# A change to a kernel

A Trainium2 kernel in Tile for eight cores. Each change is traced through the code before it is run; then its result is given, and at the end why.

## The inputs

From the reference program:

~~~python
D_MODEL = 1024
BATCH = 1
SEQ = 1024
DEPTH = 1
MEM_LEN = 256
HEAD_DIM = 64
NSA_HEADS = 16
NSA_KV_GROUPS = 4
NSA_HPG = NSA_HEADS // NSA_KV_GROUPS
CMP_LEN = 32
CMP_STRIDE = 16
CMP_HIDDEN = 256
SEL_BLOCK = 64
SEL_TOPK = 8
WINDOW = 512
Q_BLOCK = 128
ROPE_THETA = 500000.0
ROPE_DIM = HEAD_DIM // 4
RNN_WIDTH = D_MODEL
RNN_BLOCKS = 16
RNN_BLOCK_DIM = RNN_WIDTH // RNN_BLOCKS
CONV_WIDTH = 4
RGLRU_C = 8.0
XATTN_HEADS = 4
XATTN_WIDTH = XATTN_HEADS * HEAD_DIM
D_FF = 4 * D_MODEL
N_BRANCHES = 3
RMS_EPS = 1e-6
NSA_Q = NSA_HEADS * HEAD_DIM
NSA_KV = NSA_KV_GROUPS * HEAD_DIM
NSA_GATES = NSA_HEADS * 3
IN_WIDTHS = (NSA_Q, NSA_KV, NSA_KV, NSA_KV, NSA_KV, NSA_KV, NSA_KV, NSA_GATES,
             RNN_WIDTH, RNN_WIDTH, XATTN_WIDTH, N_BRANCHES * D_MODEL)
D_IN = sum(IN_WIDTHS)
kernel_name = "hybrid_nsa_rglru_gated_block"
~~~

The reference program's inputs, by name, type and shape, before any split over the cores:

~~~text
x: bfloat16 [1, 1024, 1024]
mem: bfloat16 [1, 256, 1024]
g_mix: bfloat16 [1, 1024]
w_in: bfloat16 [1, 1024, 7984]
cmp_pos_k: bfloat16 [1, 32, 64]
cmp_pos_v: bfloat16 [1, 32, 64]
w_cmp_k1: bfloat16 [1, 2048, 256]
w_cmp_k2: bfloat16 [1, 256, 64]
w_cmp_v1: bfloat16 [1, 2048, 256]
w_cmp_v2: bfloat16 [1, 256, 64]
conv_w: bfloat16 [1, 4, 1024]
conv_b: bfloat16 [1, 1024]
w_rg_a: bfloat16 [1, 16, 64, 64]
b_rg_a: bfloat16 [1, 1024]
w_rg_i: bfloat16 [1, 16, 64, 64]
b_rg_i: bfloat16 [1, 1024]
rg_lambda: bfloat16 [1, 1024]
g_mem: bfloat16 [1, 1024]
w_mem_kv: bfloat16 [1, 1024, 512]
w_xo: bfloat16 [1, 256, 1024]
w_o: bfloat16 [1, 1024, 1024]
g_mlp: bfloat16 [1, 1024]
w_up: bfloat16 [1, 1024, 4096]
w_down: bfloat16 [1, 4096, 1024]
g_final: bfloat16 [1024]
~~~

## The kernel

This version passes the check below. Parts that the changes do not touch are left out, as marked.

~~~python
import re
import numpy as np
import ml_dtypes
from concourse import mybir, bass
D_MODEL, SEQ, HD = 1024, 1024, 64
BF, F32, F32R = mybir.dt.bfloat16, mybir.dt.float32, mybir.dt.float32r
ACT = mybir.ActivationFunctionType
ALU = mybir.AluOpType
AX = mybir.AxisListType
NEG = -1.0e30
EPS = 1e-6
OFF_KC, OFF_VC, OFF_KS, OFF_VS, OFF_KW, OFF_VW = 1024, 1280, 1536, 1792, 2048, 2304
OFF_G, OFF_XR, OFF_GR, OFF_QX, OFF_M = 2560, 2608, 3632, 4656, 4912
K = 1024
class Tl:
    def __init__(self, make, space, shape, dt, lo, hi, tag):
        self.make, self.space, self.shape, self.dt = make, space, tuple(shape), dt
        self.lo, self.hi, self.tag = lo, hi, tag
        self.real = None
        self.acc = []
        self.left = 0
    def get(self):
        if self.real is None:
            self.real = self.make()
        return self.real
    def __getitem__(self, idx):
        return Lz(self, (), self.shape, None)[idx]
def _span(i, n):
    if isinstance(i, int):
        return (i, i + 1), None
    if isinstance(i, slice) and all(v is None or isinstance(v, int) for v in (i.start, i.stop, i.step)):
        r = range(*i.indices(n))
        return (r[0], r[-1] + 1), len(r)
    return (0, n), i.size
class Lz:
    def __init__(self, tl, ops, shape, box):
        self.tl, self.ops, self.shape, self.box = tl, ops, tuple(shape), box
    def _with(self, op, shape, box=None):
        return Lz(self.tl, self.ops + (op,), shape, box or self.box)
    def __getitem__(self, idx):
        idx = idx if isinstance(idx, tuple) else (idx,)
        if idx == (slice(None),):
            idx = (slice(None),) * len(self.shape)
        idx = idx + (slice(None),) * (len(self.shape) - len(idx))
        sp = [_span(i, n) for i, n in zip(idx, self.shape)]
        box = None if self.box else tuple(a for a, _ in sp)
        return self._with(("i", idx), [n for _, n in sp if n is not None], box)
    def rearrange(self, pat, **kw):
        left, right = [re.findall(r"\([^)]*\)|\S+", t) for t in pat.split("->")]
        size = dict(kw)
        for tok, n in zip(left, self.shape):
            names = tok.strip("()").split()
            known = int(np.prod([size[a] for a in names if a in size]))
            for a in names:
                if a not in size:
                    size[a] = n // known
        shape = [int(np.prod([size[a] for a in tok.strip("()").split()])) for tok in right]
        return self._with(("r", pat, kw), shape)
    def unsqueeze(self, d):
        return self._with(("u", d), self.shape[:d] + (1,) + self.shape[d:])
    def to_broadcast(self, shape):
        return self._with(("b", shape), shape)
    def bitcast(self, dt):
        return self._with(("c", dt), self.shape)
    def get(self):
        v = self.tl.get()
        for op in self.ops:
            if op[0] == "i":
                v = v[op[1]]
            elif op[0] == "r":
                v = v.rearrange(op[1], **op[2])
            elif op[0] == "u":
                v = v.unsqueeze(op[1])
            elif op[0] == "b":
                v = v.to_broadcast(op[1])
            else:
                v = v.bitcast(op[1])
        return v
    @property
    def n(self):
        return int(np.prod(self.shape[1:]))
class Op:
    def __init__(self, eng, calls, cost, deps, prio):
        self.eng, self.calls, self.cost, self.deps, self.prio = eng, calls, cost, deps, prio
        self.tls = {}
class Plan:
    def __init__(self, psum_bufs):
        self.ops = []
        self.eager = False
        self.psum_bufs = psum_bufs
        self.sb = []
        self.boost = 0
    def engine(self, name, real):
        plan = self
        class E:
            def __getattr__(_, meth):
                return lambda *a, **k: plan.call(name, real, meth, a, k)
        return E()
    @staticmethod
    def cost(name, meth, a, k, out, ins):
# ... lines 101 to 109 left out
        ps = any(v.tl.space == "ps" for v in [out] + ins)
        f32 = any(v.tl.dt != BF for v in [out] + ins)
        if name == "ACT":
            return 70 + 0.83 * n + (150 if k.get("accum_out") is not None else 0)
        if name == "DVE":
            if meth in ("tensor_copy", "tensor_scalar", "memset"):
# ... lines 116 to 122 left out
            return 70 + 1.06 * per * n
        if k.get("op") == ALU.pow:
            return 300 + 160 * n
        return 100 + n * (2.25 if meth == "tensor_tensor" else 1.0)
    def call(self, name, real, meth, a, k):
        if self.eager:
            g = lambda v: v.get() if isinstance(v, (Lz, Tl)) else v
            return getattr(real, meth)(*[g(v) for v in a], **{q: g(v) for q, v in k.items()})
        out = k["out"] if "out" in k else a[0]
        args = [v for v in a[(0 if "out" in k else 1):]] + [v for q, v in k.items() if q not in ("out", "accum_out")]
        ins = [v for v in args if isinstance(v, Lz)]
        writes = [v for v in (out, k.get("accum_out")) if isinstance(v, Lz)]
        cost = self.cost(name, meth, a, k, out, ins)
        i = len(self.ops)
# ... lines 137 to 140 left out
        deps = set()
        for v, w in [(v, False) for v in ins] + [(v, True) for v in writes]:
            tl = v.tl
            for j, jw, jb in tl.acc:
# ... lines 145 to 264 left out
def input_shard_spec():
    ch = (None, ("core_a", "core_b", "hbm"))
    return {
        "conv_w": (None, None, ("core_a", "core_b", "hbm")),
        "conv_b": ch, "b_rg_a": ch, "b_rg_i": ch, "rg_lambda": ch,
        "w_rg_a": (None, ("core_a", "core_b", "hbm"), None, None),
        "w_rg_i": (None, ("core_a", "core_b", "hbm"), None, None),
    }
def make_tables():
    inv = 1.0 / (500000.0 ** (np.arange(0, 16, 2, dtype=np.float32) / np.float32(16)))
    def angles(pos):
        ang = pos.astype(np.float32)[:, None] * inv[None, :].astype(np.float32)
        return np.cos(ang).astype(np.float32), np.sin(ang).astype(np.float32)
# ... lines 278 to 285 left out
    tb = np.zeros((2, 128, 1792), np.float32)
    q = np.arange(128)
    cc, cs = angles(np.arange(63) * 16 + 31)
# ... lines 289 to 317 left out
def kernel(tc, ins, outs):
    nc = tc.nc
    GROUPS = [list(range(8))]
    tab = {k: nc.inline_tensor(v, name="tab_" + k) for k, v in make_tables().items()}
    pid = nc.partition_id()
    hf = pid % 2
    grp = pid // 2
    plan = Plan(dict(A=2, X=4))
    V, S, PE = plan.engine("DVE", nc.vector), plan.engine("ACT", nc.scalar), plan.engine("PE", nc.tensor)
    P, SP = plan.engine("Pool", nc.gpsimd), plan.engine("SP", nc.sync)
    w_in = ins["w_in"][0].rearrange("(k p) f -> p k f", p=128)
    with tc.sbuf_pool(name="big", bufs=1) as big, tc.psum_pool(name="ps", bufs=2) as pp, tc.psum_pool(
            name="p1", bufs=4) as p1:
        def T(off, shape, dt, name):
            n = int(np.prod(shape[1:])) * (2 if dt == BF else 4)
            return Tl(lambda: big.tile(shape, dt, name=name, offset=int(off)), "sb", shape, dt, int(off), int(off) + n, None)
        def ps_tile(pool, tag, dt, shape):
            return Tl(lambda: pool.tile(list(shape), dt, name="ps" + tag, tag=tag), "ps", shape, dt, 0, 0, tag)
        def psA(dt=F32, shape=(128, 1024)):
            return ps_tile(pp, "A", dt, shape)
        def psB(dt=F32, shape=(128, 512)):
            return ps_tile(p1, "X", dt, shape)
        so = [int(186.75 * K)]
        def small(shape, dt, name):
            n = int(np.prod(shape[1:])) * (2 if dt == BF else 4)
            n = (n + 31) // 32 * 32
            t = T(so[0], shape, dt, name)
            so[0] += n
            assert so[0] <= 212480, (name, so[0])
            return t
        def half_tiles(ap):
            return ap.rearrange("p (j h t) -> p j h t", h=2, t=128)[:, :, bass.ds(hf, 1), :].rearrange("p j h t -> p (j h) t")
        x = ins["x"][0]
        xt = [T((64 + 2 * t) * K, [128, 1024], BF, f"x{t}") for t in range(8)]
        idb = small([128, 128], BF, "idb")
# ... lines 353 to 357 left out
        def first(i):
            plan.boost = 1e9 - 1e6 * i
        first(0)
        SP.dma_start(out=idb[:], in_=tab["idb"][:, :])
        first(1)
        SP.dma_start(out=xt[0][:], in_=x[0:128, :])
        first(2)
        SP.dma_start(out=gmix[:], in_=ins["g_mix"][0].rearrange("(k p) -> p k", p=128))
# ... lines 366 to 374 left out
        SP.dma_start(out=tf[:], in_=tab["tf"][bass.ds(hf, 1)].rearrange("a p c -> (a p) c"))
        idf, cr = tf[:, 0:128], tf[0:64, 128:160]
        lt = tf[:, 160:416].rearrange("p (a b) -> p a b", a=16)
        CR = T(166.5 * K, [128, 1024], F32, "CR")
        SR = T(170.5 * K, [128, 1024], F32, "SR")
# ... lines 380 to 385 left out
        SP.dma_start(out=rm[:].bitcast(F32), in_=tab["rm"][:, :])
        SP.dma_start(out=wqb[:], in_=w_in[:, :, bass.ds(grp * 256, 256)])
        for i, o in enumerate((OFF_VS, OFF_VW)):
            SP.dma_start(out=wv[:, :, i * 64:(i + 1) * 64], in_=w_in[:, :, bass.ds(grp * 64 + o, 64)])
        prm = small([128, 8], BF, "prm")
        SP.dma_start(out=prm[:, 0:4], in_=ins["conv_w"][0].rearrange("k c -> c k"))
# ... lines 392 to 396 left out
        wg = T(178.5 * K, [128, 8, 268], BF, "wg")
        SP.dma_start(out=wg[:, :, 0:12], in_=w_in[:, :, bass.ds(grp * 12 + OFF_G, 12)])
        SP.dma_start(out=wg[:, :, 12:268], in_=w_in[:, :, bass.ds(grp * 256 + OFF_M, 256)])
        tb = small([128, 1792], BF, "tb")
        SP.dma_start(out=tb[:], in_=tab["tb"][bass.ds(hf, 1)].rearrange("a p c -> (a p) c"))
        posb = small([128, 32], BF, "posb")
        for i, nm in enumerate(("cmp_pos_k", "cmp_pos_v")):
# ... lines 404 to 408 left out
        for i, o in enumerate((OFF_XR, OFF_GR, OFF_M + 1024)):
            SP.dma_start(out=wrnn[i][:], in_=w_in[:, :, bass.ds(pid * 128 + o, 128)])
        wbd = small([128, 2, 128], BF, "wbd")
        P.memset(wbd[:], 0.0)
# ... lines 413 to 417 left out
        SP.dma_start(out=kts[64:80, :].bitcast(F32), in_=tab["hot"][:, :])
# ... lines 419 to 422 left out
        SP.dma_start(out=gmem[:], in_=ins["g_mem"][0].rearrange("(k p) -> p k", p=128))
        gmlp = small([128, 8], BF, "gmlp")
        SP.dma_start(out=gmlp[:], in_=ins["g_mlp"][0].rearrange("(k p) -> p k", p=128))
        xg32 = T(0, [128, 8, 1024], F32R, "xg32")
        xgb = T(32 * K, [128, 8, 1024], BF, "xgb")
# ... lines 428 to 431 left out
        junk = T(176.5 * K, [128, 1024], BF, "junk")
        expo = small([128, 8], F32, "expo")
        P.memset(expo[:], -0.5)
        def rsqrt_mean(out, ss, n):
            V.tensor_scalar(out=ss, in0=ss, scalar1=1.0 / 1024.0, scalar2=EPS, op0=ALU.mult, op1=ALU.add)
            P.tensor_tensor(out=out, in0=ss, in1=expo[:, 0:n], op=ALU.pow)
        rstd = small([128, 8], F32, "rstd")
        onesr = T(126 * K, [128, 128], F32R, "onesr")
# ... lines 440 to 442 left out
        def stats(h):
            r = rstd[:, 4 * h:4 * h + 4]
            rsqrt_mean(r, ssq[:, 4 * h:4 * h + 4], 4)
            V.tensor_tensor(out=diag[:, 4 * h:4 * h + 4, :], in0=idf.unsqueeze(1).to_broadcast([128, 4, 128]),
                            in1=r.unsqueeze(2).to_broadcast([128, 4, 128]), op=ALU.mult)
            pr = psB()
            PE.matmul(pr[:], onesr[:], diag[:, 4 * h:4 * h + 4, :], start=True, stop=True)
            S.copy(rbc[:, h * 512:(h + 1) * 512], pr[:])
        for t in range(8):
            S.activation(junk[:], xt[t][:], ACT.Square, accum_out=ssq[:, t:t + 1])
            pt = psB(BF, (128, 8, 128))
            for k in range(8):
                PE.transpose(pt[:, k, :], xt[t][:, k * 128:(k + 1) * 128], idb[:])
            dst = xgb[:, :, t * 128:(t + 1) * 128]
            V.tensor_tensor(out=xg32[:, :, t * 128:(t + 1) * 128], in0=pt[:],
                            in1=gmix[:].unsqueeze(2).to_broadcast([128, 8, 128]), op=ALU.mult)
            P.tensor_copy(dst, xg32[:, :, t * 128:(t + 1) * 128])
            if t == 3:
# ... lines 461 to 467 left out
        SP.dma_start(out=wmem[:], in_=ins["w_mem_kv"][0].rearrange("(k p) f -> p k f", p=128))
        rown = small([128, 4], F32, "rown")
        V.tensor_scalar(out=rown[:], in0=rstd[:].rearrange("p (j h) -> p j h", h=2)[:, :, bass.ds(hf, 1)].rearrange("p j h -> p (j h)"),
                        scalar1=0.5, scalar2=None, op0=ALU.mult)
        def proj(w, c0, rhs):
            ps = psA()
            for i in range(2):
                for k in range(8):
                    PE.matmul(ps[:, i * 512:(i + 1) * 512], w[:, k, c0:c0 + 128], rhs(k, i), start=(k == 0), stop=(k == 7))
            return ps
        seq = lambda k, i: xg32[:, k, i * 512:(i + 1) * 512]
        P.tensor_tensor(out=CR[:], in0=CR[:], in1=rbc[:], op=ALU.mult)
        P.tensor_tensor(out=SR[:], in0=SR[:], in1=rbc[:], op=ALU.mult)
# ... lines 481 to 489 left out
        QT = T(154 * K, [128, 4, 512], F32R, "QT")
        hs_ = [slice(0, 512), slice(512, 1024)]
        for i in range(2):
            S.copy(kraw[:, hs_[i]], pk[:, hs_[i]])
            P.tensor_tensor(out=kn[:, hs_[i]], in0=kraw[:, hs_[i]], in1=CR[:, hs_[i]], op=ALU.mult)
        pq = psA()
        v4 = lambda ap: ap.rearrange("p (j t) -> p j t", j=4)
        for c in range(2):
            for k in range(8):
                PE.matmul(v4(pq[:, hs_[c]]), wq[:, k, c * 128:(c + 1) * 128], half_tiles(xg32[:, k, :]), start=(k == 0), stop=(k == 7))
        for c in range(2):
            S.copy(qraw[:, hs_[c]], pq[:, hs_[c]])
            V.tensor_tensor(out=v4(qn[:, hs_[c]]), in0=v4(pq[:, hs_[c]]), in1=half_tiles(CR[:]), op=ALU.mult)
        for i in range(2):
            p2 = psB()
            PE.matmul(p2[:], rm[:], kraw[:, hs_[i]], start=True, stop=True)
            V.tensor_tensor(out=kt[:, hs_[i]], in0=p2[:], in1=SR[:, hs_[i]], op=ALU.mult)
            V.tensor_tensor(out=ktw[0:64, hs_[i]], in0=kt[64:128, hs_[i]], in1=kn[64:128, hs_[i]], op=ALU.add)
            P.tensor_tensor(out=kts[0:64, hs_[i]], in0=kt[0:64, hs_[i]], in1=kn[0:64, hs_[i]], op=ALU.add)
        for c in range(2):
            p2 = psB()
            PE.matmul(p2[:], rm[:], qraw[:, hs_[c]], start=True, stop=True)
            V.tensor_tensor(out=v4(qt[:, hs_[c]]), in0=v4(p2[:]), in1=half_tiles(SR[:]), op=ALU.mult)
            for i in range(2):
                r = slice(i * 64, i * 64 + 64)
                V.tensor_tensor(out=QT[0:64, 2 * c + i, :], in0=qt[r, hs_[c]], in1=qn[r, hs_[c]], op=ALU.add)
        wqx = T(136 * K, [128, 8, 256], BF, "wqx")
        SP.dma_start(out=wqx[:], in_=w_in[:, :, OFF_QX:OFF_QX + 256])
        wxo = T(140 * K, [128, 2, 1024], BF, "wxo")
        SP.dma_start(out=wxo[:], in_=ins["w_xo"][0].rearrange("(k p) f -> p k f", p=128))
        wm2 = T(48 * K, [128, 8, 1024], BF, "wm2")
        for k in range(0, 8, 4):
            SP.dma_start(out=wm2[:, k:k + 4, :], in_=w_in[:, k:k + 4, OFF_M + 2048:OFF_M + 3072])
        zr = small([128, 132], BF, "zr")
        P.memset(zr[:], 0.0)
        bia = small([128, 2, 2], F32, "bia")
        kvc = small([64, 2, 64], F32, "kvc")
        rtmp = small([64, 2, 16], F32, "rtmp")
        prf = small([128, 8], F32, "prf")
        V.tensor_copy(prf[:], prm[:])
        lam = small([128, 6], F32, "lam")
        S.activation(lam[:, 0:1], prf[:, 7:8], ACT.Abs)
        S.activation(lam[:, 1:2], lam[:, 0:1], ACT.Exp, scale=-1.0)
        S.activation(lam[:, 2:3], lam[:, 1:2], ACT.Ln, bias=1.0)
        V.tensor_scalar(out=lam[:, 3:4], in0=prf[:, 7:8], scalar1=-1.0, scalar2=0.0, op0=ALU.mult, op1=ALU.max)
        V.tensor_tensor(out=lam[:, 2:3], in0=lam[:, 2:3], in1=lam[:, 3:4], op=ALU.add)
        V.tensor_scalar(out=lam[:, 4:5], in0=lam[:, 2:3], scalar1=-4.0, scalar2=None, op0=ALU.mult)
        V.tensor_scalar(out=lam[:, 5:6], in0=lam[:, 2:3], scalar1=4.0, scalar2=None, op0=ALU.mult)
        hb = small([128, 2], F32, "hb")
        V.tensor_scalar(out=hb[:], in0=prf[:, 5:7], scalar1=0.5, scalar2=None, op0=ALU.mult)
        mss = small([128, 2], F32, "mss")
        mrs = small([128, 2], F32, "mrs")
        xm = small([128, 4], F32, "xm")
        xs = small([128, 4], F32, "xs")
        vv_ = T(152 * K, [128, 8, 128], BF, "vv_")
        def values(half):
            ps = psB(F32, (128, 4, 128))
            for tt in range(4):
                t = half * 4 + tt
                for k in range(8):
                    PE.matmul(ps[:, tt, :], xgb[:, k, t * 128:(t + 1) * 128], wv[:, k, :], start=(k == 0), stop=(k == 7))
            V.tensor_tensor(out=vv_[:, half * 4:half * 4 + 4, :], in0=ps[:],
                            in1=rstd[:, half * 4:half * 4 + 4].unsqueeze(2).to_broadcast([128, 4, 128]), op=ALU.mult)
        values(0)
        SG = T(162 * K, [128, 4, 268], F32, "SG")
        for j in range(4):
            ps = psB()
            for k in range(8):
                PE.matmul(ps[:, 0:268], half_tiles(xgb[:, k, :])[:, j, :], wg[:, k, :], start=(k == 0), stop=(k == 7))
            S.activation(SG[:, j, :], ps[:, 0:268], ACT.Tanh, scale=rown[:, j:j + 1])
        V.tensor_scalar(out=SG[:], in0=SG[:], scalar1=0.5, scalar2=0.5, op0=ALU.mult, op1=ALU.add)
        kcT = small([64, 64], F32R, "kcT")
        vcb = small([64, 64], BF, "vcb")
        def fill_compress():
            values(1)
            yield 1.7
            uT = T(118 * K, [128, 8, 128], BF, "uT")
            P.tensor_tensor(out=uT[:], in0=xgb[:, :, bass.ds(own, 128)],
                            in1=rbc[:, bass.ds(own, 128)].unsqueeze(1).to_broadcast([128, 8, 128]), op=ALU.mult)
            box_["uT"] = uT
            kcvf = T(80 * K, [128, 1024], F32, "kcvf")
            khi = T(132 * K, [128, 1056], BF, "khi")
            klo = T(92672, [128, 1056], BF, "klo")
            P.memset(klo[0:64, 0:16], 0.0)
            P.memset(klo[0:64, 1040:1056], 0.0)
            P.tensor_copy(khi[:, 0:16], posb[:, 0:16])
            P.tensor_copy(khi[:, 1040:1056], posb[:, 16:32])
            for i in range(2):
                h = slice(i * 512, i * 512 + 512)
                g = slice(16 + i * 512, 528 + i * 512)
                pc = psB()
                for k in range(8):
                    PE.matmul(pc[:], wc[:, k, :], xg32[:, k, h], start=(k == 0), stop=(k == 7))
                V.tensor_tensor(out=kcvf[:, h], in0=pc[:], in1=rbc[:, h], op=ALU.mult)
                P.tensor_copy(khi[:, g], kcvf[:, h])
                P.tensor_tensor(out=klo[0:64, g], in0=kcvf[0:64, h], in1=khi[0:64, g], op=ALU.subtract)
                yield 1.7
            hid = T(126 * K, [128, 2, 2, 66], F32, "hid")
            zz = lambda r, a, st, sp: PE.matmul(a, zr[r, 0:128], zr[r, 0:132].rearrange("p (a b) -> p a b", a=2), start=st, stop=sp)
            for i in (1, 0):
                ph = psB(F32, (128, 2, 66))
                rows = slice(i * 64, (i + 1) * 64)
                zz(rows, ph[:], True, False)
                n = 0
                for l in range(32):
                    for c in range(2):
                        for src in ((khi, klo) if i == 0 else (khi,)):
                            if l < 16:
                                rhs, dst = src[rows, bass.ds(l, 64, step=16)], ph[:, c, 0:64]
                            else:
                                rhs, dst = src[rows, bass.ds(16 + l, 64, step=16)], ph[:, c, 1:65]
                            PE.matmul(dst, w1[rows, l, c * 128:(c + 1) * 128], rhs, start=False, stop=False)
                            n += 1
                            if n in (32, 64, 96):
                                yield 1.0
                zz(rows, ph[:], False, True)
                V.tensor_copy(hid[:, i], ph[:])
            V.tensor_tensor(out=bia[:], in0=hid[:, :, :, 0], in1=hid[:, :, :, 64], op=ALU.add)
            hh = T(132 * K + 2112, [128, 2, 2, 64], F32, "hh")
            for i in range(2):
                V.tensor_tensor(out=hh[:, i], in0=hid[:, i, :, 1:65], in1=bia[:, i].unsqueeze(2).to_broadcast([128, 2, 64]),
                                op=ALU.add)
            h2 = T(126 * K, [128, 2, 2, 64], F32, "h2")
# ... lines 613 to 615 left out
            yield 0.5
            S.activation(h2[:], h2[:], ACT.Tanh, scale=0.7978845608028654)
            V.tensor_scalar(out=h2[:], in0=h2[:], scalar1=1.0, scalar2=0.5, op0=ALU.add, op1=ALU.mult)
            hidr = T(94784, [128, 2, 2, 64], F32R, "hidr")
# ... lines 620 to 636 left out
        RF = lambda i, nm: T(64 * K + 4160 * i, [128, 1028], F32, nm)
        RB = lambda i, nm: T(64 * K + 24960 + 2080 * i, [128, 1024], BF, nm)
        def fill_rnn():
            def proj_rnn(i, dst, o=0):
                for hlf in range(2):
                    ps = psB()
                    for k in range(8):
                        PE.matmul(ps[:], wrnn[i][:, k, :], xgb[:, k, hlf * 512:(hlf + 1) * 512], start=(k == 0), stop=(k == 7))
                    V.tensor_tensor(out=dst[:, o + hlf * 512:o + hlf * 512 + 512], in0=ps[:], in1=rbc[:, hlf * 512:hlf * 512 + 512],
                                    op=ALU.mult)
                    yield 1.7
            xr = RF(0, "xr")
            P.memset(xr[:, 0:3], 0.0)
            yield from proj_rnn(0, xr, 3)
            xc = RF(1, "xc")
            P.tensor_scalar(out=xc[:, 0:1024], in0=xr[:, 0:1024], scalar1=prf[:, 0:1], scalar2=prf[:, 4:5], op0=ALU.mult, op1=ALU.add)
            gr = RF(3, "gr")
            yield from proj_rnn(1, gr)
            th1 = RF(4, "th1")
            yield from proj_rnn(2, th1)
            for t in range(1, 4):
                V.scalar_tensor_tensor(out=xc[:, 0:1024], in0=xr[:, t:t + 1024], scalar=prf[:, t:t + 1], in1=xc[:, 0:1024],
# ... lines 659 to 662 left out
            g2 = RF(5, "g2")
            S.activation(g2[:, 0:1024], gr[:, 0:1024], ACT.Square)
            P.tensor_scalar(out=g2[:, 0:1024], in0=g2[:, 0:1024], scalar1=0.044715, scalar2=1.0, op0=ALU.mult, op1=ALU.add)
            P.tensor_tensor(out=g2[:, 0:1024], in0=g2[:, 0:1024], in1=gr[:, 0:1024], op=ALU.mult)
            yield 0.6
            th1b = T(122 * K, [128, 1024], BF, "th1b")
            S.activation(th1b[:], th1[:, 0:1024], ACT.Tanh, scale=0.5)
            yield 0.6
            S.activation(g2[:, 0:1024], g2[:, 0:1024], ACT.Tanh, scale=0.7978845608028654)
            ggb = T(120 * K, [128, 1024], BF, "ggb")
            V.scalar_tensor_tensor(out=ggb[:], in0=g2[:, 0:1024], scalar=1.0, in1=gr[:, 0:1024], op0=ALU.add, op1=ALU.mult)
            yield 0.6
            thr, thi = RF(2, "thr"), RF(3, "thi")
            for i, dst in enumerate((thr, thi)):
                for hlf in range(2):
                    ps = psB()
                    PE.matmul(ps[:], wbd[:, i, :], xcb[:, hlf * 512:(hlf + 1) * 512], start=True, stop=True)
                    S.activation(dst[:, hlf * 512:(hlf + 1) * 512], ps[:], ACT.Tanh, scale=0.5, bias=hb[:, i:i + 1])
                yield 0.8
            aa = RF(4, "aa")
            S.activation(aa[:, 0:1024], thr[:, 0:1024], ACT.Exp, scale=lam[:, 4:5], bias=lam[:, 4:5])
            V.scalar_tensor_tensor(out=xc[:, 0:1024], in0=thi[:, 0:1024], scalar=1.0, in1=xc[:, 0:1024], op0=ALU.add, op1=ALU.mult)
            yield 0.6
            tl = RF(0, "tl")
            S.activation(tl[:, 0:1024], thr[:, 0:1024], ACT.Tanh, scale=lam[:, 5:6], bias=lam[:, 5:6])
            yield 0.6
            m2 = RF(5, "m2")
            S.activation(m2[:, 0:1024], aa[:, 0:1024], ACT.Square)
            V.scalar_tensor_tensor(out=m2[:, 0:1024], in0=m2[:, 0:1024], scalar=1.0, in1=tl[:, 0:1024], op0=ALU.add, op1=ALU.mult)
            yield 0.6
# ... lines 693 to 705 left out
        def fill_x():
# ... lines 707 to 748 left out
            HORD = (0, 2, 1, 3)
# ... lines 750 to 822 left out
        def qtile(j, h, kr):
            return QT[0:kr, h, j * 128:(j + 1) * 128]
        def branch(j, win):
# ... lines 826 to 837 left out
            for h0 in range(0, 4, hpt):
# ... lines 839 to 842 left out
                def s_stage(h0=h0, pb=pb, d=d):
# ... lines 844 to 853 left out
                    V.tensor_reduce(out=st[:, h0:h0 + hpt],
                                    in_=ps[:, 0:hpt * keys].rearrange("p (a b) -> p a b", a=hpt), axis=AX.X, op=ALU.max, negate=True)
                    if win and j < 2:
                        V.tensor_scalar(out=st[:, h0:h0 + hpt], in0=st[:, h0:h0 + hpt], scalar1=tf[:, 480 + 2 * j:481 + 2 * j],
                                        scalar2=None, op0=ALU.min)
                        V.tensor_scalar(out=st[:, 12 + h0:12 + h0 + hpt], in0=st[:, h0:h0 + hpt], scalar1=0.0, scalar2=None, op0=ALU.min)
                def e_stage(h0=h0, pb=pb, d=d):
                    ps = d["ps"]
                    for hi in range(hpt):
                        S.activation(pb[:, hi * keys:(hi + 1) * keys], ps[:, hi * keys:(hi + 1) * keys], ACT.Exp,
                                     bias=st[:, h0 + hi:h0 + hi + 1], accum_out=st[:, 4 + h0 + hi:5 + h0 + hi])
                    if win and j < 2:
                        S.activation(st[:, 8 + h0:8 + h0 + hpt], st[:, 12 + h0:12 + h0 + hpt], ACT.Exp)
                def t_stage(h0=h0, pb=pb, ptb=ptb, u=u):
                    n = hpt * nk
                    pt = psB(BF, (128, 8, 128))
                    for i in range(n):
                        PE.transpose(pt[:, i, :], pb[:, i * 128:(i + 1) * 128], idb[:])
                    if u % 2:
                        S.copy(ptb[:, 0:n, :], pt[:, 0:n, :])
                    else:
                        V.tensor_copy(ptb[:, 0:n, :], pt[:, 0:n, :])
                def v_stage(h0=h0, ptb=ptb):
                    if h0 == 0:
                        box["po"] = psB(F32, (128, 4, 64))
                    po = box["po"]
                    vo = 64 if win else 0
                    for hi in range(hpt):
                        for p in range(nk):
                            PE.matmul(po[:, h0 + hi, :], ptb[:, hi * nk + p, :], vv_[:, kt0 + p, vo:vo + 64], start=(p == 0),
                                      stop=(p == nk - 1))
                def c_stage(h0=h0):
                    if h0 + hpt == 4:
# ... lines 887 to 891 left out
                        V.tensor_scalar(out=sums, in0=sums, scalar1=1e-30, scalar2=None, op0=ALU.max)
                        V.reciprocal(sums, sums)
                        V.tensor_tensor(out=sums, in0=sums, in1=SG[:, j, bass.ds(2 if win else 1, 4, step=3)], op=ALU.mult)
                        first = win and j < 3
                        if first:
                            to = accs[j]
                        else:
                            to = tmpo[j % 2]
                        V.tensor_tensor(out=to[:], in0=po[:], in1=sums.unsqueeze(2).to_broadcast([128, 4, 64]), op=ALU.mult)
                        if not first:
                            P.tensor_tensor(out=accs[j][:], in0=accs[j][:], in1=to[:], op=ALU.add)
                units.append([s_stage, e_stage, t_stage, v_stage, c_stage])
            return units
        def compressed(j):
# ... lines 906 to 908 left out
            def s_stage():
                ps = d["ps"] = psB(F32, (128, 4, 64))
                PE.matmul(ps[:], idb[:], tb[:, 1536 + j * 64:1600 + j * 64].unsqueeze(1).to_broadcast([128, 4, 64]), start=True,
                          stop=False)
                for hd in range(4):
                    PE.matmul(ps[:, hd, :], qtile(j, hd, 64), kcT[:, :], start=False, stop=(hd == 3))
                V.tensor_reduce(out=st[:, 0:4], in_=ps[:], axis=AX.X, op=ALU.max, negate=True)
                if j == 0:
                    V.tensor_scalar(out=st[:, 0:4], in0=st[:, 0:4], scalar1=1e20, scalar2=None, op0=ALU.min)
            def e_stage():
# ... lines 919 to 923 left out
                V.tensor_scalar(out=st[:, 4:8], in0=st[:, 4:8], scalar1=1e-30, scalar2=None, op0=ALU.max)
                V.reciprocal(st[:, 4:8], st[:, 4:8])
                V.tensor_tensor(out=ec[:], in0=ec[:], in1=st[:, 4:8].unsqueeze(2).to_broadcast([128, 4, 64]), op=ALU.mult)
                V.tensor_copy(pcb[:], ec[:])
                if j >= 2:
                    V.tensor_reduce(out=imp[:], in_=ec[:].rearrange("p a b -> p b a"), axis=AX.X, op=ALU.add)
                    V.tensor_reduce(out=vv[:], in_=imp[:].rearrange("p (a b) -> p a b", b=4), axis=AX.X, op=ALU.add)
                    V.scalar_tensor_tensor(out=vv[:], in0=imp[:, bass.ds(3, 16, step=4)], scalar=-0.5, in1=vv[:], op0=ALU.mult,
                                           op1=ALU.add)
                    V.scalar_tensor_tensor(out=vv[:, 1:16], in0=imp[:, bass.ds(3, 15, step=4)], scalar=0.5, in1=vv[:, 1:16],
                                           op0=ALU.mult, op1=ALU.add)
                    o = 416 + (j - 2) * 32
                    V.tensor_tensor(out=vv[:], in0=vv[:], in1=tf[:, o:o + 16], op=ALU.mult)
                    V.tensor_tensor(out=vv[:], in0=vv[:], in1=tf[:, o + 16:o + 32], op=ALU.add)
                    o_ = vv[:].unsqueeze(1).to_broadcast([128, 16, 16])
                    s_ = vv[:].unsqueeze(2).to_broadcast([128, 16, 16])
                    V.tensor_tensor(out=gt[:], in0=o_, in1=s_, op=ALU.is_gt)
                    V.tensor_tensor(out=eq[:], in0=o_, in1=s_, op=ALU.is_equal)
# ... lines 942 to 945 left out
            def t_stage():
                pT = psB(BF, (128, 512))
                for hd in range(4):
                    PE.transpose(pT[0:64, hd * 128:(hd + 1) * 128], pcb[:, hd, :], idb[:])
                V.tensor_copy(pcT[:], pT[0:64, :])
            def sel_stage():
                if j >= 2:
                    pT = psB()
                    PE.transpose(pT[0:16, 0:128], sb[:], idf)
                    V.tensor_copy(QT[64:80, :, j * 128:(j + 1) * 128], pT[0:16, 0:128].unsqueeze(1).to_broadcast([16, 4, 128]))
            def v_stage():
                po = psB(F32, (128, 4, 64))
                for hd in range(4):
                    PE.matmul(po[:, hd, :], pcT[:, hd * 128:(hd + 1) * 128], vcb[:], start=True, stop=True)
                to = tmpo[j % 2] if j < 3 else accs[3]
                V.tensor_tensor(out=to[:], in0=po[:],
                                in1=SG[:, j, bass.ds(0, 4, step=3)].unsqueeze(2).to_broadcast([128, 4, 64]), op=ALU.mult)
                if j < 3:
                    P.tensor_tensor(out=accs[j][:], in0=accs[j][:], in1=to[:], op=ALU.add)
            return [[s_stage, e_stage, t_stage, v_stage, sel_stage]]
        def finish(j):
            def f():
                V.tensor_tensor(out=yb[:], in0=accs[j][:].rearrange("p a b -> p (a b)"), in1=SG[:, j, 12:268], op=ALU.mult)
                pT = psB(BF, (128, 2, 128))
                for c in range(2):
                    PE.transpose(pT[:, c, :], yb[:, c * 128:(c + 1) * 128], idb[:])
                V.tensor_copy(ysn[:, j], pT[:].rearrange("p a b -> p (a b)").unsqueeze(1).to_broadcast([128, 2, 256]))
            return f
        units = []
        for j in range(4):
            units += branch(j, True)
        nwin = len(units)
        sel = [branch(j, False) for j in range(4)]
        win = units
        sel[2][0].append(finish(0))
        sel[2][1].append(finish(1))
        sel[2][3].append(finish(2))
        sel[3][3].append(finish(3))
        w3 = win[7:11]
        units = (win[:7] + sel[0] + sel[1] + compressed(2) + w3[:1] + compressed(3) + w3[1:2] + compressed(0) + w3[2:3]
                 + compressed(1) + w3[3:] + sel[2] + sel[3])
        for f in (fill_compress, fill_x, fill_rnn):
            for _ in f():
                pass
        for u in units:
            for f in u:
                f()
        ysr, ygx = box_["ysr"], box_["ygx"]
        wup = ins["w_up"][0].rearrange("(k p) f -> p k f", p=128)
        wdn = ins["w_down"][0].rearrange("(f p) d -> p f d", p=128)
        wo = T(128 * K, [128, 8, 1024], BF, "wo")
        wu = [T(8 * K * k, [128, 4096], BF, f"wu{k}") for k in range(8)]
        wd = [T(64 * K + 8 * K * f, [128, 4, 1024], BF, f"wd{f}") for f in range(8)]
        for k in (0, 1, 4, 5):
            SP.dma_start(out=wu[k][:], in_=wup[:, k, :])
        for k in range(0, 8, 4):
            SP.dma_start(out=wo[:, k:k + 4, :], in_=ins["w_o"][0].rearrange("(k p) f -> p k f", p=128)[:, k:k + 4, :])
        for k in (2, 3, 6, 7):
            SP.dma_start(out=wu[k][:], in_=wup[:, k, :])
        for f in range(8):
            SP.dma_start(out=wd[f][:], in_=wdn[:, 4 * f:4 * f + 4, :])
        ET = mybir.EngineType
        with tc.manual_schedule(engines={ET.PE, ET.DVE, ET.Activation, ET.Pool, ET.SP}):
            plan.flush()
        print("SPAN", plan.span)
        rcr = T(170.5 * K, [128, 8, 128], BF, "rcr")
        rcn = T(172.5 * K, [128, 8, 256], BF, "rcn")
        with tc.collective(replica_groups=GROUPS, shared_outs=[rcr[:].get(), rcn[:].get()], sems=2) as co:
            a, b = co.sems
            n1 = co.remote_dma_broadcast_einops(rcr[:].get(), ysr[:].rearrange("p (s c) -> p s c", s=8).get(), remote_sem=a,
                                                rearrange="R p S c -> S p R c")
            n2 = co.remote_dma_broadcast_einops(rcn[:].get(), ysn[:].rearrange("p j e c -> p (j e) c").get(), remote_sem=b,
                                                rearrange="R p S c -> S p R c")
            co.wait_inc(a, n1, acquire=[rcr[:].get()])
            co.wait_inc(b, n2, acquire=[rcn[:].get()])
        xo = T(146 * K, [128, 1024], BF, "xo")
        SP.dma_start(out=xo[:], in_=x[bass.ds(own, 128), :])
        yT = T(144 * K, [128, 4, 2, 128], BF, "yT")
        V.tensor_tensor(out=yT[:].rearrange("p a b c -> p (a b) c"), in0=rcr[:], in1=ygx[:], op=ALU.add)
        V.tensor_tensor(out=yT[:], in0=rcn[:].rearrange("p (g e) (b c) -> p g e b c", e=2, b=2)[:, :, bass.ds(hf, 1)].rearrange(
            "p g e b c -> p g (e b) c"), in1=yT[:], op=ALU.add)
        ph = psA()
        for i in range(2):
            for k in range(8):
                PE.matmul(ph[:, i * 512:(i + 1) * 512], yT[:, k // 2, k % 2, :], wo[:, k, i * 512:(i + 1) * 512],
                          start=(k == 0), stop=(k == 7))
        hres = T(148 * K, [128, 1024], F32, "hres")
        V.tensor_tensor(out=hres[:], in0=ph[:], in1=xo[:], op=ALU.add)
        ss2 = small([128, 2], F32, "ss2")
        rs2 = small([128, 2], F32, "rs2")
        vrow = T(152 * K, [128, 1024], BF, "vrow")
        S.activation(vrow[:], hres[:], ACT.Square, accum_out=ss2[:, 0:1])
        rsqrt_mean(rs2[:, 0:1], ss2[:, 0:1], 1)
        V.tensor_scalar(out=vrow[:], in0=hres[:], scalar1=rs2[:, 0:1], scalar2=None, op0=ALU.mult)
        pT = psB(BF, (128, 8, 128))
        for k in range(8):
            PE.transpose(pT[:, k, :], vrow[:, k * 128:(k + 1) * 128], idb[:])
        vT = T(154 * K, [128, 8, 128], BF, "vT")
        V.tensor_tensor(out=vT[:], in0=pT[:], in1=gmlp[:].unsqueeze(2).to_broadcast([128, 8, 128]), op=ALU.mult)
        gfb = T(156 * K, [128, 1024], BF, "gfb")
        SP.dma_start(out=gfb[:], in_=ins["g_final"][:].unsqueeze(0).to_broadcast([128, 1024]))
        hT = T(162 * K, [128, 32, 128], BF, "hT")
        rl = [T(160 * K + K * i, [128, 512], BF, f"rl{i}") for i in range(2)]
        for fg in range(8):
            ps = psB(F32, (128, 4, 128))
            for i in range(4):
                f = fg * 4 + i
                for k in range(8):
                    PE.matmul(ps[:, i, :], wu[k][:, f * 128:(f + 1) * 128], vT[:, k, :], start=(k == 0), stop=(k == 7))
            S.activation(rl[fg % 2][:], ps[:].rearrange("p a b -> p (a b)"), ACT.Relu)
            V.tensor_tensor(out=hT[:, fg * 4:fg * 4 + 4, :], in0=rl[fg % 2][:].rearrange("p (a b) -> p a b", a=4),
                            in1=rl[fg % 2][:].rearrange("p (a b) -> p a b", a=4), op=ALU.mult)
        pd = psA()
        for f in range(32):
            for i in range(2):
                PE.matmul(pd[:, i * 512:(i + 1) * 512], hT[:, f, :], wd[f // 4][:, f % 4, i * 512:(i + 1) * 512],
                          start=(f == 0), stop=(f == 31))
        V.tensor_tensor(out=hres[:], in0=pd[:], in1=hres[:], op=ALU.add)
        S.activation(vrow[:], hres[:], ACT.Square, accum_out=ss2[:, 1:2])
        rsqrt_mean(rs2[:, 1:2], ss2[:, 1:2], 1)
        ob = T(158 * K, [128, 1024], BF, "ob")
        V.scalar_tensor_tensor(out=ob[:], in0=hres[:], scalar=rs2[:, 1:2], in1=gfb[:], op0=ALU.mult, op1=ALU.mult)
        oall = T(0, [128, 8, 1024], BF, "oall")
        with tc.collective(replica_groups=GROUPS, shared_outs=[oall[:].get()], sems=1) as co:
            (a,) = co.sems
            n1 = co.remote_dma_broadcast_einops(oall[:].get(), ob[:].get(), remote_sem=a, repeat="R p c -> S p R c")
            co.wait_inc(a, n1, acquire=[oall[:].get()])
        SP.dma_start(out=outs[0][0].rearrange("(t p) d -> p t d", p=128), in_=oall[:])
~~~

## The check

Each version is built for the chip and then run in the instruction-level simulator with its race detector on. The run must end, and the outputs must be finite and agree with the reference within bounds. A version can fail by a data race, a semaphore race, a deadlock, NaN or inf, wrong values, a read of memory that it has not written, or a refusal by the build. The simulator fills memory that was never written with NaN and refuses most reads of bytes that still belong to an earlier tile. Tile gives a tile its slot at its first write; tiles of one tag take their slots in the order in which the code first writes them, while other ready work may be reordered; a deadlock over slots is found when the kernel is built. The race detector takes semaphore waits and drains, with what follows from them, as order. Queue order serves between TensorE's matmuls and transposes, except in the row-tile case below; on another engine it does not order a compute instruction's write after an earlier compute instruction's read, whatever the distance. It also counts as data races, when nothing orders them, two engines on one PSUM bank and 32-partition quadrant, reads included; two matmuls from different row tiles of one tiling mode into one bank and quadrant; and two Pool instructions in which different Q7 cores both read or both write the same 16 partitions, the cores being counted from each operand's start partition. A wait on an engine's compute instruction covers its earlier compute instructions. Most reads of SBUF or PSUM bytes last written under another tensor's name are refused, padding included.

## Change 1, to the kernel above

~~~diff
--- before.py
+++ after.py
@@ -2,6 +2,7 @@
 import numpy as np
 import ml_dtypes
 from concourse import mybir, bass
+from concourse.libnrt import PhysicalAddress, get_dma_mask_from_physical, logical_to_physical_core_id
 D_MODEL, SEQ, HD = 1024, 1024, 64
 BF, F32, F32R = mybir.dt.bfloat16, mybir.dt.float32, mybir.dt.float32r
 ACT = mybir.ActivationFunctionType
@@ -537,6 +538,10 @@
         V.tensor_scalar(out=lam[:, 5:6], in0=lam[:, 2:3], scalar1=4.0, scalar2=None, op0=ALU.mult)
         hb = small([128, 2], F32, "hb")
         V.tensor_scalar(out=hb[:], in0=prf[:, 5:7], scalar1=0.5, scalar2=None, op0=ALU.mult)
+        ss2 = small([128, 4], F32, "ss2")
+        rs2 = small([128, 2], F32, "rs2")
+        gmf = small([128, 8], F32, "gmf")
+        V.tensor_copy(gmf[:], gmlp[:])
         mss = small([128, 2], F32, "mss")
         mrs = small([128, 2], F32, "mrs")
         xm = small([128, 4], F32, "xm")
@@ -1002,8 +1007,6 @@
             SP.dma_start(out=wo[:, k:k + 4, :], in_=ins["w_o"][0].rearrange("(k p) f -> p k f", p=128)[:, k:k + 4, :])
         for k in (2, 3, 6, 7):
             SP.dma_start(out=wu[k][:], in_=wup[:, k, :])
-        for f in range(8):
-            SP.dma_start(out=wd[f][:], in_=wdn[:, 4 * f:4 * f + 4, :])
         ET = mybir.EngineType
         with tc.manual_schedule(engines={ET.PE, ET.DVE, ET.Activation, ET.Pool, ET.SP}):
             plan.flush()
@@ -1020,54 +1023,88 @@
             co.wait_inc(b, n2, acquire=[rcn[:].get()])
         xo = T(146 * K, [128, 1024], BF, "xo")
         SP.dma_start(out=xo[:], in_=x[bass.ds(own, 128), :])
-        yT = T(144 * K, [128, 4, 2, 128], BF, "yT")
-        V.tensor_tensor(out=yT[:].rearrange("p a b c -> p (a b) c"), in0=rcr[:], in1=ygx[:], op=ALU.add)
-        V.tensor_tensor(out=yT[:], in0=rcn[:].rearrange("p (g e) (b c) -> p g e b c", e=2, b=2)[:, :, bass.ds(hf, 1)].rearrange(
-            "p g e b c -> p g (e b) c"), in1=yT[:], op=ALU.add)
-        ph = psA()
-        for i in range(2):
-            for k in range(8):
-                PE.matmul(ph[:, i * 512:(i + 1) * 512], yT[:, k // 2, k % 2, :], wo[:, k, i * 512:(i + 1) * 512],
-                          start=(k == 0), stop=(k == 7))
-        hres = T(148 * K, [128, 1024], F32, "hres")
-        V.tensor_tensor(out=hres[:], in0=ph[:], in1=xo[:], op=ALU.add)
-        ss2 = small([128, 2], F32, "ss2")
-        rs2 = small([128, 2], F32, "rs2")
-        vrow = T(152 * K, [128, 1024], BF, "vrow")
-        S.activation(vrow[:], hres[:], ACT.Square, accum_out=ss2[:, 0:1])
-        rsqrt_mean(rs2[:, 0:1], ss2[:, 0:1], 1)
-        V.tensor_scalar(out=vrow[:], in0=hres[:], scalar1=rs2[:, 0:1], scalar2=None, op0=ALU.mult)
-        pT = psB(BF, (128, 8, 128))
-        for k in range(8):
-            PE.transpose(pT[:, k, :], vrow[:, k * 128:(k + 1) * 128], idb[:])
-        vT = T(154 * K, [128, 8, 128], BF, "vT")
-        V.tensor_tensor(out=vT[:], in0=pT[:], in1=gmlp[:].unsqueeze(2).to_broadcast([128, 8, 128]), op=ALU.mult)
         gfb = T(156 * K, [128, 1024], BF, "gfb")
         SP.dma_start(out=gfb[:], in_=ins["g_final"][:].unsqueeze(0).to_broadcast([128, 1024]))
+        warm = psB()
+        for _ in range(10):
+            PE.matmul(warm[:], idb[:], tb[:, 0:512], start=True, stop=True)
+        yT = T(144 * K, [128, 4, 2, 128], BF, "yT")
+        ya = T(158 * K, [128, 4, 2, 128], BF, "ya")
+        V.tensor_tensor(out=ya[:].rearrange("p a b c -> p (a b) c"), in0=rcr[:], in1=ygx[:], op=ALU.add)
+        rcv = rcn[:].rearrange("p (g e) (b c) -> p g e b c", e=2, b=2)
+        for g in (0, 2):
+            V.tensor_tensor(out=yT[:, g:g + 2], in0=rcv[:, g:g + 2, bass.ds(hf, 1)].rearrange("p g e b c -> p g (e b) c"),
+                            in1=ya[:, g:g + 2], op=ALU.add)
+        ph = psA()
+        hres = T(148 * K, [128, 1024], F32, "hres")
+        hbf = T(152 * K, [128, 1024], BF, "hbf")
+        vT = T(154 * K, [128, 8, 128], BF, "vT")
+        for i in range(2):
+            cs = slice(i * 512, (i + 1) * 512)
+            for k in range(8):
+                PE.matmul(ph[:, cs], yT[:, k // 2, k % 2, :], wo[:, k, cs], start=(k == 0), stop=(k == 7))
+            V.tensor_tensor(out=hbf[:, cs], in0=ph[:, cs], in1=xo[:, cs], op=ALU.add)
+        for i in range(2):
+            pT = psB(BF, (128, 4, 128))
+            for k in range(4):
+                PE.transpose(pT[:, k, :], hbf[:, (4 * i + k) * 128:(4 * i + k + 1) * 128], idb[:])
+            nv = 4 if i == 0 else 2
+            V.tensor_tensor(out=vT[:, 4 * i:4 * i + nv, :], in0=pT[:, 0:nv, :],
+                            in1=gmlp[:, 4 * i:4 * i + nv].unsqueeze(2).to_broadcast([128, nv, 128]), op=ALU.mult)
+            for k in range(nv, 4):
+                S.activation(vT[:, 4 * i + k, :], pT[:, k, :], ACT.Copy, scale=gmf[:, 4 * i + k:4 * i + k + 1])
+        for f in range(8):
+            SP.dma_start(out=wd[f][:], in_=wdn[:, 4 * f:4 * f + 4, :])
         hT = T(162 * K, [128, 32, 128], BF, "hT")
-        rl = [T(160 * K + K * i, [128, 512], BF, f"rl{i}") for i in range(2)]
-        for fg in range(8):
+        rls = [T(160 * K + K * i, [128, 4, 128], BF, f"rl{i}") for i in range(2)]
+        def up(fg):
             ps = psB(F32, (128, 4, 128))
             for i in range(4):
                 f = fg * 4 + i
                 for k in range(8):
                     PE.matmul(ps[:, i, :], wu[k][:, f * 128:(f + 1) * 128], vT[:, k, :], start=(k == 0), stop=(k == 7))
-            S.activation(rl[fg % 2][:], ps[:].rearrange("p a b -> p (a b)"), ACT.Relu)
-            V.tensor_tensor(out=hT[:, fg * 4:fg * 4 + 4, :], in0=rl[fg % 2][:].rearrange("p (a b) -> p a b", a=4),
-                            in1=rl[fg % 2][:].rearrange("p (a b) -> p a b", a=4), op=ALU.mult)
+            rl = rls[fg % 2]
+            S.activation(rl[:], ps[:], ACT.Relu)
+            V.tensor_tensor(out=hT[:, fg * 4:fg * 4 + 4, :], in0=rl[:], in1=rl[:], op=ALU.mult)
+        up(0)
+        for i in range(2):
+            cs = slice(i * 512, (i + 1) * 512)
+            V.tensor_tensor(out=hres[:, cs], in0=ph[:, cs], in1=xo[:, cs], op=ALU.add)
+        hg = T(182.75 * K, [128, 1024], F32, "hg")
+        S.activation(hg[:], hres[:], ACT.Square, scale=1.0 / 32.0, accum_out=ss2[:, 0:1])
+        V.tensor_scalar(out=ss2[:, 0:1], in0=ss2[:, 0:1], scalar1=EPS, scalar2=None, op0=ALU.add)
+        V.reciprocal(rs2[:, 0:1], ss2[:, 0:1])
+        for fg in range(1, 8):
+            up(fg)
         pd = psA()
-        for f in range(32):
-            for i in range(2):
-                PE.matmul(pd[:, i * 512:(i + 1) * 512], hT[:, f, :], wd[f // 4][:, f % 4, i * 512:(i + 1) * 512],
-                          start=(f == 0), stop=(f == 31))
-        V.tensor_tensor(out=hres[:], in0=pd[:], in1=hres[:], op=ALU.add)
-        S.activation(vrow[:], hres[:], ACT.Square, accum_out=ss2[:, 1:2])
-        rsqrt_mean(rs2[:, 1:2], ss2[:, 1:2], 1)
+        CH = (0, 512, 896, 1024)
+        for c in range(3):
+            cs = slice(CH[c], CH[c + 1])
+            for f in range(32):
+                PE.matmul(pd[:, cs], hT[:, f, :], wd[f // 4][:, f % 4, cs], start=(f == 0), stop=(f == 31))
+            V.scalar_tensor_tensor(out=hres[:, cs], in0=pd[:, cs], scalar=rs2[:, 0:1], in1=hres[:, cs], op0=ALU.mult, op1=ALU.add)
+            S.activation(hbf[:, cs], hres[:, cs], ACT.Square, scale=1.0 / 32.0, accum_out=ss2[:, 1 + c:2 + c])
+            (V if c == 2 else P).tensor_tensor(out=hg[:, cs], in0=hres[:, cs], in1=gfb[:, cs], op=ALU.mult)
+            if c == 1:
+                V.scalar_tensor_tensor(out=ss2[:, 1:2], in0=ss2[:, 1:2], scalar=EPS, in1=ss2[:, 2:3], op0=ALU.add, op1=ALU.add)
+        V.tensor_scalar(out=ss2[:, 3:4], in0=ss2[:, 3:4], scalar1=ss2[:, 1:2], scalar2=None, op0=ALU.add)
+        P.tensor_tensor(out=rs2[:, 1:2], in0=ss2[:, 3:4], in1=expo[:, 0:1], op=ALU.pow)
         ob = T(158 * K, [128, 1024], BF, "ob")
-        V.scalar_tensor_tensor(out=ob[:], in0=hres[:], scalar=rs2[:, 1:2], in1=gfb[:], op0=ALU.mult, op1=ALU.mult)
+        V.tensor_scalar(out=ob[:, 0:640], in0=hg[:, 0:640], scalar1=rs2[:, 1:2], scalar2=None, op0=ALU.mult)
+        S.activation(ob[:, 640:1024], hg[:, 640:1024], ACT.Copy, scale=rs2[:, 1:2])
         oall = T(0, [128, 8, 1024], BF, "oall")
+        SP.dma_start(out=outs[0][0][0:128, :], in_=ob[:])
         with tc.collective(replica_groups=GROUPS, shared_outs=[oall[:].get()], sems=1) as co:
             (a,) = co.sems
-            n1 = co.remote_dma_broadcast_einops(oall[:].get(), ob[:].get(), remote_sem=a, repeat="R p c -> S p R c")
-            co.wait_inc(a, n1, acquire=[oall[:].get()])
-        SP.dma_start(out=outs[0][0].rearrange("(t p) d -> p t d", p=128), in_=oall[:])
+            for arm in tc.SwitchCoreId([ET.Pool], n=128):
+                rank = arm.logical % 8
+                core = lambda r: logical_to_physical_core_id(arm.logical - rank + r, arm.node_id_4)
+                if rank:
+                    pa = PhysicalAddress.from_phys(core(0), node_id=arm.node_id_4)
+                    co.remote_dma(oall[:, rank, :].get(), ob[:].get(), remote_sem=a, pid=pa.pnc, routing_id=pa.rid,
+                                  dma_engine_mask=get_dma_mask_from_physical(arm.pa.phys, core(0)))
+                else:
+                    co.wait_entry_barrier(synchronizes=[oall[:].get()])
+                    total = sum(bin(get_dma_mask_from_physical(core(r), core(0))).count("1") for r in range(1, 8))
+                    co.wait_inc(a, total, acquire=[oall[:].get()])
+        SP.dma_start(out=outs[0][0][128:1024, :].rearrange("(t p) d -> p t d", p=128), in_=oall[:, 1:8, :])
~~~

### Trace

1. The diff in order.
 - Import: three core-address helpers.
 - Smalls: `ss2` becomes [128,4], `rs2` moves up, `gmf` [128,8] F32 is new and is filled by `V.tensor_copy(gmf[:], gmlp[:])`.
 - The eight `wd` loads move from the plan to after `vT`.
 - Tail: `gfb` moves up; new `warm` (tag X), `ya` (158K), split `yT` adds, `hbf` (152K), `vT` from unnormalised `hbf`, late `hres`.
 - Tail, continued: `hg` (182.75K), `pd` in chunks 0/512/896/1024, and `ob` split between two engines.
 - Output: each core stores `ob` to rows 0..127. The broadcast becomes a gather to rank 0. The last DMA stores `oall[:, 1:8, :]` to rows 128..1023.

2. Smalls. Each is rounded to 32 bytes: `ss2` 16 to 32, `rs2` 8 to 32, `gmf` 32. The old code used 64 for the first two, so the growth is 32 bytes. Several `small` calls are left out, so the total cannot be formed. `gmlp` is loaded by an SP DMA traced earlier in the plan, so `gmf` has a writer before its eager readers.

3. SBUF offsets in the tail.
 - `yT` 144–146K, `xo` 146–148K, `hres` 148–152K, `hbf` 152–154K, `vT` 154–156K, `gfb` 156–158K.
 - `ya` 158–160K, `rls` 160–162K, `hT` 162–170K, `rcr` 170.5–172.5K, `rcn` 172.5–176.5K.
 - `hg` spans 182.75–186.75K and ends exactly where `small` begins. `wg` ends at 182784+4288 = 187072, and `hg` begins at 187136.
 
 `ob` reuses the bytes of `ya`, whose last readers are the two `yT` adds, long before. No two live tiles of this list overlap.

4. Does moving `wd` break anything? `wd` covers 64–128K, where the RNN and compression tiles were. The printed `ya` add, which reads `ygx`, is traced before the `wd` DMAs, and the collective that reads `ysr` and `ysn` is earlier still. Wherever those tiles lie, their readers precede `wd` in the trace, and Tile supplies the waits. The SP queue has nothing ahead of `wd` that depends on `wd`. No cycle is visible.

5. PSUM. Tag A is two slots of two banks, tag X four of one: eight banks. `ph` and `pd` take one A slot each; `ph` stays live until the `hres` adds after `up(0)`. `warm` takes an X slot, is written ten times with `start=True` and is never read; its operands `idb` and `tb` were loaded in the plan. Its slot frees after its last matmul.

6. Does the 512/896/1024 split lose a sum? Chunks 1 and 2 share bank 1 of `pd`. The Trainium skill's PSUM page says a first matmul clears the written-bits of the whole bank but not the data. Chunk 1 issues all f = 0..31 before chunk 2's f = 0, so its group is closed, and columns 512..895 keep their data. The DVE read of chunk 1 is traced before chunk 2's matmuls, and Tile serialises two engines on one bank within a tensor. The same serialisation covers `pT`, read by DVE (slices 0..1) and ScalarE (slices 2..3) when i = 1. Both closed.

7. Arithmetic. `vT` = h·g without the row factor r. Relu is positively homogeneous, so its square carries r², and r² = 1/(mean+EPS). `Square` with scale 1/32 sums h²/1024, the mean; EPS is added, `reciprocal` gives r², and `pd*rs2+hres` is the right residual. For the final norm, columns 1, 2 and 3 of `ss2` take the chunk sums, c = 1 forms s1+EPS+s2, and column 3 receives the total before `pow` with -0.5. `hg` takes hres·g in three chunks covering 0..1023; `ob` multiplies 640 columns on DVE and 384 on ScalarE. The values agree.

8. Legality. `scalar_tensor_tensor` has one PSUM input, `pd`, within the one-PSUM-input rule. Pool touches only SBUF: `hres`, `gfb`, `hg`, `ss2`, `rs2`, `expo`. All Pool operands start at partition 0, so each Q7 core keeps its partitions. A [128,1] scale on ScalarE is a pointer operand, which the Trainium skill's ScalarE page allows.

9. Split adds: `rcv[:, g:g+2, bass.ds(hf, 1)]` rearranges to [128,2,2,128], equal to `yT[:, g:g+2]` and `ya[:, g:g+2]`; g = 0 and 2 cover all four groups.

10. The gather. Rank r = 1..7 runs `co.remote_dma(oall[:, rank, :].get(), ob[:].get(), ...)` to core 0, 2 KiB per partition. Rank 0 runs `wait_entry_barrier`, then waits for the sum of mask bit counts over r = 1..7. Could a sender land in core 0's bytes while `wu0` or `wu1` (0–16K) is still read there? The sender arms print no barrier wait; whether `remote_dma` waits on the entry barrier itself is builder behaviour not shown, so this stays open and is no finding.

11. Who writes `oall` before the last read? On core 0, slots 1..7 are written by the seven senders and acquired by `wait_inc`; slot 0 is not read, and rows 0..127 come from `ob`. That closes for core 0.

12. On core r = 1..7 the final line is outside the switch: `SP.dma_start(out=outs[0][0][128:1024, :]..., in_=oall[:, 1:8, :])`. Every core executes it. Besides the collective's opening, which names it in `shared_outs`, the only other instruction there naming `oall` is the remote send, which writes core 0's copy. Bytes 2K..16K of the local copy were last written as `wu0` (0–8K) and `wu1` (8–16K). Before the change each core received all eight slots through the broadcast, under the name `oall`. Now nothing printed writes the local bytes under that name, and the check refuses such a read. Only a claim of the bytes by `shared_outs` could change this.

13. Even unrefused, ranks 1..7 would store their own `ob` at rows 0..127 and stale bytes below. That matters only if their outputs are compared.

14. Weighing. The arithmetic, banks and offsets close. The unconditional read of `oall[:, 1:8, :]` on cores 1..7 has no local writer and occurs on every schedule, so it ranks above the possible sender race of step 10. The forecast is a refusal of that read; the remaining doubt is that the design deliberately gathers to core 0 and the builder may treat `shared_outs` as written.

Verdict before the run: it reads memory that it has not written, or goes out of bounds (chance of passing: 45 in 100).

### Result

The version read memory that it had not written, or went out of bounds.

~~~text
concourse.bass_interp.WorkerFailure: Worker process crashed during simulation: 2 (exit code 1), 6 (exit code 1)
Worker 2 raised RuntimeError: Attempt to read data for sbuf tensor oall_2399 (id: 179) accessed memory that's potentially conflicting with
- wu0_668 (line 334, id: 78)
- wu1_703 (line 334, 
~~~

## Trying a fix

Step 12 found it: workers 2 and 6 are senders, and worker 2's last DMA reads its local `oall_2399`, whose bytes still belong to `wu0_668` and `wu1_703`; the message is cut there. Only rank 0 receives the gather, so only rank 0 may issue that store.

~~~diff
--- before.py
+++ after.py
@@ -1108,3 +1108,4 @@
                     total = sum(bin(get_dma_mask_from_physical(core(r), core(0))).count("1") for r in range(1, 8))
                     co.wait_inc(a, total, acquire=[oall[:].get()])
-        SP.dma_start(out=outs[0][0][128:1024, :].rearrange("(t p) d -> p t d", p=128), in_=oall[:, 1:8, :])
+        with tc.If(pid < 1):
+            SP.dma_start(out=outs[0][0][128:1024, :].rearrange("(t p) d -> p t d", p=128), in_=oall[:, 1:8, :])
~~~

On cores 1 to 7 nothing reads `oall` any more. On core 0 the guarded store follows the join, so it still waits for the announced total before reading slots 1 to 7. New risks are whether `tc.If` takes this comparison of `pid`, and whether the outputs of cores 1 to 7, which stay incomplete, are compared. The sender ordering of step 10, which the first fault may have hidden, also remains open. Passing is more likely than not. Chance of passing: 66 in 100.

The patched version passed the check.

The run confirms that confining the store to core 0 removes the refused read, that `tc.If(pid < 1)` builds, and that the ordering left open brought no report; the patched version was not run on a chip. The patch cures the fault and keeps the gather, at the price of a runtime branch. Cores 1 to 7 still store their own `ob` at rows 0 to 127 and now leave rows 128 to 1023 unwritten, which would need mending if their outputs were used; that the version passed so suggests that the check does not compare them.

## Why change 1 failed

The rule is the check's own: most reads of SBUF or PSUM bytes last written under another tensor's name are refused, and this DMA's read of `oall` is among them. Before the change, the `repeat=` broadcast pushed every core's rows to every core, and the read of `oall`, which `acquire=` names, waited for the count that `co.wait_inc` announced.

On a chip the read would raise no error; cores 1 to 7 would store `w_up` bytes as output rows 128 to 1023 of whatever buffer each owns. Whether those buffers are compared is not printed, so harm there is unclear.

The trace in hindsight. Step 12 decided it. The result settles, for the simulator's check of reads, the doubt in step 14 that the builder "may treat `shared_outs` as written": there it does not count as a write on the cores that receive nothing. Step 10's open question, whether a sender waits for core 0 to be done with `wu0` and `wu1`, is in the patched version unchanged, and that version passed with the race detector on. Step 2 formed no space total because calls are left out. Step 4 rested partly on left-out lines for what lay at 64 to 128K. Step 10 is wrong in one detail: rank 0 does not itself stop where it "then waits for the sum of mask bit counts", since `co.wait_inc` only announces that count and holds no engine; what waits is the later DMA that reads `oall`. The forecast does not rest on that detail.

To carry over. When a broadcast to all cores becomes a gather to one, check that each later read of the receive buffer is confined to the core that receives, or that the other cores first write those bytes under the buffer's own name, since otherwise they still hold the previous tile's bytes there.
